# A change to a kernel

A Trainium2 kernel in Tile. Each change is traced through the code before it is run; then its result is given, and at the end why.

## The inputs

From the reference program:

~~~python
D_MODEL = 1024
BATCH = 1
SEQ = 512
DEPTH = 2
GRID_W = 64
CTX_LEN = 256
HEAD_DIM = 64
ROPE_THETA = 10000.0
Q_BLOCK = 128
RMS_EPS = 1e-6
H_A = 8
NOPE_A = 64
ROPE_A = 32
V_A = 64
Q_LORA = 384
KV_LORA = 256
H_B = 8
KV_B = 2
G_B = H_B // KV_B
AB_IN = Q_LORA + KV_LORA + ROPE_A + H_B * HEAD_DIM + 2 * KV_B * HEAD_DIM
AB_OUT = H_A * V_A + H_B * HEAD_DIM
H_C = 16
WIN_R = 8
WIN_C = 16
C_WIDTH = H_C * HEAD_DIM
N_GROUPS = 4
EXPERTS_PER_GROUP = 8
N_EXPERTS = N_GROUPS * EXPERTS_PER_GROUP
TOP_K = 2
D_EXPERT = 512
MOE_BLOCK = 128
N_EVEN = (DEPTH + 1) // 2
N_ODD = DEPTH // 2
kernel_name = "hybrid_mla_gqa_natten_hmoe_prefix_dit"
_drawn_inputs = setup_inputs
def setup_inputs(seed: int = 0) -> dict:
    key = jax.random.key(seed)
    ks = jax.random.split(key, 32)
    def nrm(k, shape, scale):
        return jax.random.normal(k, shape, jnp.float32) * scale
    def gain(k, shape):
        return 1.0 + nrm(k, shape, 0.1)
    D = D_MODEL
    return {
        "x": nrm(ks[0], (BATCH, SEQ, D), 1.0),
        "c": nrm(ks[1], (BATCH, D), 1.0),
        "ctx": nrm(ks[2], (BATCH, CTX_LEN, D), 1.0),
        "c_ctx": nrm(ks[3], (D,), 1.0),
        "w_ada": nrm(ks[4], (DEPTH, D, 6 * D), 0.02),
        "b_ada": nrm(ks[5], (DEPTH, 6 * D), 0.02),
        "norm_mix": gain(ks[6], (DEPTH, D)),
        "norm_ffn": gain(ks[7], (DEPTH, D)),
        "norm_final": gain(ks[8], (D,)),
        "ab_w_in": nrm(ks[9], (N_EVEN, D, AB_IN), D ** -0.5),
        "ab_w_out": nrm(ks[10], (N_EVEN, AB_OUT, D), AB_OUT ** -0.5),
        "mla_q_norm": gain(ks[11], (N_EVEN, Q_LORA)),
        "mla_w_q_up": nrm(ks[12], (N_EVEN, Q_LORA, H_A * (NOPE_A + ROPE_A)), Q_LORA ** -0.5),
        "mla_kv_norm": gain(ks[13], (N_EVEN, KV_LORA)),
        "mla_w_kv_up": nrm(ks[14], (N_EVEN, KV_LORA, H_A * (NOPE_A + V_A)), KV_LORA ** -0.5),
        "gqa_q_norm": gain(ks[15], (N_EVEN, HEAD_DIM)),
        "gqa_k_norm": gain(ks[16], (N_EVEN, HEAD_DIM)),
        "na_w_in": nrm(ks[17], (N_ODD, D, 3 * C_WIDTH), D ** -0.5),
        "na_w_out": nrm(ks[18], (N_ODD, C_WIDTH, D), C_WIDTH ** -0.5),
        "na_rpb": nrm(ks[19], (N_ODD, H_C, 2 * WIN_R - 1, 2 * WIN_C - 1), 0.1),
        "moe_w_rg": nrm(ks[20], (DEPTH, D, N_GROUPS), D ** -0.5),
        "moe_b_rg": nrm(ks[21], (DEPTH, N_GROUPS), 0.01),
        "moe_w_re": nrm(ks[22], (DEPTH, D, N_EXPERTS), D ** -0.5),
        "moe_b_re": nrm(ks[23], (DEPTH, N_EXPERTS), 0.01),
        "moe_w_gate": nrm(ks[24], (DEPTH, N_EXPERTS, D, D_EXPERT), D ** -0.5),
        "moe_w_up": nrm(ks[25], (DEPTH, N_EXPERTS, D, D_EXPERT), D ** -0.5),
        "moe_w_down": nrm(ks[26], (DEPTH, N_EXPERTS, D_EXPERT, D), D_EXPERT ** -0.5),
    }
def setup_inputs(seed=0):
    import zlib
    import numpy as np
    out = dict(_drawn_inputs(seed))
    spreads = {}
    factors = {'norm_mix': 3.024,
     'mla_q_norm': 5.839,
     'mla_kv_norm': 3.243,
     'gqa_q_norm': 6.833,
     'gqa_k_norm': 6.488,
     'na_rpb': 8.0,
     'moe_b_rg': 24.976,
     'moe_b_re': 4.228}
    for name, (base, spread) in spreads.items():
        noise = np.random.default_rng([zlib.crc32(name.encode()), seed]).standard_normal(out[name].shape)
        drawn = base * np.exp(spread * noise) if base else spread * noise
        out[name] = __import__('jax').numpy.asarray(drawn.astype(out[name].dtype))
    for name, factor in factors.items():
        out[name] = (out[name] * factor).astype(out[name].dtype)
    return out
~~~

## The kernel

This version passes the check below. Parts that the changes do not touch are left out, as marked.

~~~python
from contextlib import ExitStack
import concourse.bass as bass
import concourse.tile as tile
from concourse import mybir
from concourse._compat import with_exitstack
from concourse.masks import make_identity
F32 = mybir.dt.float32
F32R = mybir.dt.float32r
BF16 = mybir.dt.bfloat16
I32 = mybir.dt.int32
U32 = mybir.dt.uint32
AF = mybir.ActivationFunctionType
OP = mybir.AluOpType
# ... lines 14 to 21 left out
BIG = 1.0e30
@with_exitstack
def block_kernel(ctx: ExitStack, tc: tile.TileContext, A: dict, out: bass.AP):
    nc = tc.nc
    psum = ctx.enter_context(tc.tile_pool(name="psum", bufs=2, space=PSUM))
    cp = ctx.enter_context(tc.tile_pool(name="consts", bufs=1, reuse_waits="tile"))
    dp = ctx.enter_context(tc.tile_pool(name="dram", bufs=1, space=DRAM))
    sm = ctx.enter_context(tc.tile_pool(name="small", bufs=2, reuse_waits="tile"))
    sw = ExitStack()
    wp = sw.enter_context(tc.tile_pool(name="wslots", bufs=1, reuse_waits="tile"))
# ... lines 32 to 46 left out
    mm = nc.tensor.matmul
    act = nc.scalar.activation
    V = nc.vector
# ... lines 50 to 66 left out
    V.tensor_scalar(sg, sg, 1.0, None, op0=OP.add)
# ... lines 68 to 82 left out
        def tile(self, shape, dt, name, bufs=1):
            if name not in self.d:
                n = 1
                for i in shape[1:]:
                    n *= i
                vs = [self.t[:, self.n + i * n:self.n + i * n + n] for i in range(bufs)]
                if len(shape) == 3:
                    vs = [v.rearrange("p (a b) -> p a b", a=shape[1]) for v in vs]
                self.n += n * bufs
                self.d[name] = [0, vs]
            d = self.d[name]
            d[0] += 1
            return d[1][(d[0] - 1) % len(d[1])]
# ... lines 96 to 148 left out
        V.tensor_tensor(t, y, y, op=OP.mult)
        V.tensor_tensor(t, t, v, op=OP.mult)
        V.tensor_scalar(t, t, -0.5, 1.5, op0=OP.mult, op1=OP.add)
        V.tensor_tensor(y, y, t, op=OP.mult)
# ... lines 153 to 166 left out
    def norm_tile(l, pool, t, x, bufs=2):
        sq = pool.tile([128, 1024], F32, name="sq", bufs=1)
        ss = sm.tile([128, 1], F32, name="ss")
        act(sq, x, AF.Square, accum_out=ss)
        r = rsqrt_mean(ss, D, 1, "rn")
        dg = pool.tile([128, 128], F32, name="dg", bufs=bufs)
        V.tensor_scalar(dg, idf, r, None, op0=OP.mult)
# ... lines 174 to 199 left out
        V.tensor_tensor(dst_lo, src, dst_hi.bitcast(F32), op=OP.subtract)
# ... lines 201 to 343 left out
    def av_units(h, oT, pp):
# ... lines 345 to 347 left out
        if h.local is None:
            def unit(i):
# ... lines 350 to 352 left out
                if i < 2:
                    for hf in range(2):
                        mm(h.ps[64 * hf:64 * hf + 64, 0:128], h.V(i), h.PT["c", i][:, 128 * hf:128 * hf + 128],
                           start=False, stop=(i == 1), skip_group_check=True)
            for i in (5, 0, 1, 2, 3, 4):
                units.append([lambda i=i: unit(i)])
        else:
            def cunit(i):
                for hf in range(2):
                    mm(h.ps[64 * hf:64 * hf + 64, 0:256], h.V(i), h.PT["c", i][:, 256 * hf:256 * hf + 256],
                       start=False, stop=(i == 1), skip_group_check=True)
            def lunits(parts):
                for j, hf, a, b, start in parts:
                    q0 = max(0, j - 1) * 128
                    mm(h.ps[64 * hf:64 * hf + 64, a - 256 * hf:b - 256 * hf], h.V(2 + j),
                       h.PT[j][:, a - q0:b - q0], start=start, stop=False, skip_group_check=True)
# ... lines 369 to 373 left out
        w = 192 if h.local is None else 128
        def sums():
            b, first, last = h.batch
            if first:
                b.ps = psum.tile([128, 512], F32, tag="m1", name="ps_sum", bufs=1)
            row = 2 * h.dst[0] + h.dst[1]
            for g in range(4):
                mm(b.ps[32 * g:32 * g + 32, :w], ehot[:, 31 - row:63 - row], h.acc[:, g * w:(g + 1) * w],
                   start=first, stop=last, skip_group_check=True)
        def evac():
            c, r = h.dst
# ... lines 385 to 391 left out
    def norm_units(b, oT, pn, pp, selh):
        w = b.w
        def inv():
# ... lines 395 to 399 left out
            b.R = pn.tile([128, 2, 4 * w], F32R, name="invd", bufs=1)
            for a in range(2):
                nc.gpsimd.tensor_tensor(b.R[:, a].rearrange("p (g n) -> p g n", g=4),
                                        x[:, 1 + a, None, :w].to_broadcast([128, 4, w]),
                                        grp[:, :, None].to_broadcast([128, 4, w]), op=OP.mult)
        def pair(c):
            n = 2 * w if w == 192 else 4 * w
            for c0 in range(0, 4 * w, n):
                ps = P("a")
                for a in range(2):
                    mm(ps[:, :n], selh[:, 2 * c:2 * c + 2, :].rearrange("p h d -> p (h d)"), b.R[:, a, c0:c0 + n],
# ... lines 411 to 413 left out
    def run_heads(heads, prep, oT, pp, pn, extra=None, filler=None, begun=False, third=None):
# ... lines 415 to 434 left out
        for i in range(n):
# ... lines 436 to 449 left out
            with tc.high_priority():
                for j in range(6):
                    run(au, j)
                due.append((sums, heads[i]))
# ... lines 454 to 461 left out
            if i == 3:
                nc.gpsimd.tensor_copy(selh, sel32[:, 0:16, None].to_broadcast([128, 16, 64]))
# ... lines 464 to 477 left out
    pq = st1.enter_context(tc.tile_pool(name="l0p", bufs=2, reuse_waits="tile"))
# ... lines 479 to 482 left out
    pws = sws.enter_context(tc.tile_pool(name="l0s", bufs=1, reuse_waits="tile", side="right"))
# ... lines 484 to 504 left out
    def w_raw(k, c0, width, eng=nc.gpsimd):
        st = pws.tile([128, 768], F32, name="wps", bufs=4)
        eng.dma_start(st[:, :width], A["w_in0"][k * 128:(k + 1) * 128, c0:c0 + width])
        return st
    W0 = [pq.tile([128, 4, 2, 768], F32R, tag="wpa", name="wpa", bufs=1)]
    raws = []
    def w_parts(ks, c0, width):
        for k in ks:
            st = raws.pop(0) if raws else w_raw(k, c0, width)
            w = W0[k // 4][:, k % 4]
            split(w[:, 0, :width], w[:, 1, :width], st[:, :width])
    def w_first(ks):
        raws.extend(w_raw(k, 672, 768, nc.sync) for k in ks)
    def proj_part(t, pss, pieces, ks):
        for k in ks:
            for a, b, s, e in ((0, 0, k == 0, False), (0, 1, False, False), (1, 0, False, k == 7)):
                for ps, (p0, p1) in zip(pss, pieces):
                    mm(ps[:, :p1 - p0], hT[:, a, k, t * 128:(t + 1) * 128], W0[k // 4][:, k % 4, b, p0:p1], start=s, stop=e)
# ... lines 523 to 527 left out
    def ada_ahead():
        while ada_q and len(ada_pend) < 2:
            l, j = ada_q.pop(0)
            ada_pend.append((l, j, ada_load(l, j)))
    def ada_pump():
# ... lines 533 to 535 left out
        if ada_pend:
            ada_fin.append(ada_step(*ada_pend.pop(0)))
# ... lines 538 to 561 left out
    W0.append(pq.tile([128, 4, 2, 768], F32R, tag="wpb", name="wpb", bufs=1))
# ... lines 563 to 590 left out
    def proj_group(c0, width, pieces, evac, early=None, fill=None, begun=()):
# ... lines 592 to 595 left out
        for t in range(6):
            if fill and 1 <= t < 5:
                fill(t + 1)
            pss = begun[t] if t < len(begun) else proj_ps(pieces)
            if t >= len(begun):
                proj_part(t, pss, pieces, range(4))
            if left:
                left()
            proj_part(t, pss, pieces, range(4, 8))
            left = evac(t, pss)
# ... lines 606 to 611 left out
    def rope_tok(dst, t, nh, npair, cos, sin, pool):
        v = t.rearrange("p (h i two) -> p h i two", h=nh, two=2)
        o = dst.rearrange("p (h i two) -> p h i two", h=nh, two=2)
        c = cos[:, None, :].to_broadcast([128, nh, npair])
        s = sin[:, None, :].to_broadcast([128, nh, npair])
# ... lines 617 to 626 left out
    def evac_g(t, pss):
        a, b = pss
        sq = pq.tile([128, 640], F32, name="sqg", bufs=1)
        act(sq[:, 0:512], a, AF.Square)
        act(sq[:, 512:640], b[:, 0:128], AF.Square)
        ss = sm.tile([128, 10], F32, name="ssg")
        V.reduce_sum(ss, sq.rearrange("p (h d) -> p h d", d=64), axis=AX.X)
        r = rsqrt_mean(ss, 64, 10, "rg")
        act(vG[:, t, :], b[:, 128:256], AF.Copy)
        q = pq.tile([128, 640], F32, name="qraw", bufs=1) if t >= 2 else qtok[:, t, :]
        V.tensor_tensor(q[:, 0:512].rearrange("p (j s d) -> p s j d", s=2, d=64),
                        a.rearrange("p (s j d) -> p s j d", s=2, d=64),
                        r[:, 0:8].rearrange("p (s j) -> p s j", s=2)[:, :, :, None].to_broadcast([128, 2, 4, 64]),
                        op=OP.mult)
        V.tensor_tensor(q[:, 512:640].rearrange("p (h d) -> p h d", d=64),
                        b[:, 0:128].rearrange("p (h d) -> p h d", d=64),
                        r[:, 8:10, None].to_broadcast([128, 2, 64]), op=OP.mult)
        V.tensor_tensor(q, q, grow, op=OP.mult)
        if t >= 2:
            rope_tok(qtok[:, t, :], q, 10, 32, trig[:, t - 2, 0:32], trig[:, t - 2, 32:64], pq)
    def evac_m(t, pss):
        a, b = pss
        sq = pq.tile([128, 640], F32, name="sqg", bufs=1)
        ss = sm.tile([128, 2], F32, name="ssm")
        act(sq[:, 0:384], a[:, :384], AF.Square, accum_out=ss[:, 0:1])
        act(sq[:, 384:640], b[:, :256], AF.Square, accum_out=ss[:, 1:2])
        V.tensor_scalar(ss[:, 1:2], ss[:, 1:2], 384.0 / 256.0, None, op0=OP.mult)
        r = rsqrt_mean(ss, 384, 2, "rm")
# ... lines 655 to 683 left out
    def tok_to_T(src_cols, fn, spans=SPANS, rs=(0, 1), tag="a"):
        for (t0, nt, c0) in spans:
            ps = P(tag)
            n = nt * 128
            for i in range(nt):
# ... lines 689 to 694 left out
    def early():
        sws.close()
        pe = sk.enter_context(tc.tile_pool(name="l0e", bufs=1, reuse_waits="tile", side="right"))
        pe0.append(pe)
        E = pe.tile([128, 3, 2, 768], F32R, tag="A0", name="KQ0")
        KT.extend(E[:, i] for i in range(2))
        QT.append(E[:, 2])
        for x in KT + QT:
            nc.gpsimd.tensor_copy(x[:, 1, :], zeros.to_broadcast([128, 768]))
        def key_ones():
            for i in range(2):
                m = 64 - 64 * i
                nc.gpsimd.tensor_copy(KT[i][m:m + 1, 1, :], ones[m:m + 1].to_broadcast([1, 768]))
# ... lines 708 to 729 left out
    def keep_pool(st, n):
        kept[n] = st.enter_context(tc.tile_pool(name="w" + n, bufs=1, reuse_waits="tile", side="right"))
    keep_pool(sA, "A")
    oT = kept["A"].tile([128, 8, 768], F32, tag="A1", name="oT")
# ... lines 734 to 773 left out
    for i in range(8):
# ... lines 775 to 781 left out
        h.V = (lambda c, g=hd // 4: vG[:, c, g * 64:(g + 1) * 64])
        h.dst = (4 + hd // 2, hd % 2)
        heads.append(h)
    for i in range(8):
# ... lines 786 to 791 left out
        h.V = (lambda c, i=i: vM[:, c, i * 64:(i + 1) * 64])
        h.dst = (i // 2, i % 2)
        heads.append(h)
# ... lines 795 to 803 left out
    def prep0(i):
        h = heads[i]
        if i < 8:
# ... lines 807 to 815 left out
            if i >= 2:
                t = i - 2
                ps = P("a")
                for kk in range(2):
                    mm(ps, cT[:, 3 + kk, t * 128:(t + 1) * 128], wv[:, kk, :], start=(kk == 0), stop=(kk == 1))
# ... lines 821 to 829 left out
        if m % 2 == 0:
            w = wk_t[m // 2]
            pss = [(P("a"), 0, 256), (P("a"), 256, 512)]
            for kk in range(2):
                for ps, c0, n in pss:
                    mm(ps[:, :n], w[:, kk, :], cT[:, 3 + kk, c0:c0 + n], start=(kk == 0), stop=(kk == 1))
            for ps, c0, n in pss:
# ... lines 837 to 843 left out
        for k in range(3):
            for a, b in ((0, 0), (0, 1), (1, 0)):
                for ps, cols in ((pc_[:, :256], slice(0, 256)), (pl_, slice(256, 768))):
                    mm(ps, wP[a][:, k], cP[k][b][:, cols], start=(k == 0 and a == 0 and b == 0), stop=(k == 2 and a == 1))
# ... lines 848 to 866 left out
    def routing_consts(pool):
# ... lines 868 to 876 left out
        c["iota"] = pool.tile([128, 192], F32, name="iota")
        nc.gpsimd.iota(c["iota"], pattern=[[1, 192]], base=0, channel_multiplier=0,
                       allow_small_or_imprecise_dtypes=True)
        c["tok1"] = pool.tile([128, 6], F32, name="tok1")
        nc.gpsimd.iota(c["tok1"], pattern=[[128, 6]], base=1, channel_multiplier=1,
                       allow_small_or_imprecise_dtypes=True)
        c["dst"] = [pool.tile([128, 6], F32, name=f"dst{k}") for k in range(2)]
        V.tensor_scalar(c["dst"][0], c["tok1"], 2.0, -1.0, op0=OP.mult, op1=OP.add)
        V.tensor_scalar(c["dst"][1], c["tok1"], 2.0, None, op0=OP.mult)
        c["qoff"] = pool.tile([128, 1], F32, name="qoff")
        V.memset(c["qoff"][0:64], -2.0)
        V.memset(c["qoff"][64:128], -1.0)
        c["qoff4"] = pool.tile([128, 1], F32, name="qoff4")
        for g in range(4):
            V.memset(c["qoff4"][32 * g:32 * g + 32], float(g - 4))
        return c
    RC = routing_consts(cp)
    class Lay:
        pass
    def mixer_out(l, sx, oT, o_close, tiles, order, norm, x_load, wraw, raw_close, pump, nearly, nslots, early=(),
                  keep=(), lo_slot=None, freed=(), last_freed=None, xs=lambda: []):
        sw = ExitStack()
        pw = sw.enter_context(tc.tile_pool(name=f"ow{l}", bufs=1, reuse_waits="tile", side="right"))
# ... lines 900 to 924 left out
        def product(t, j0=0, j1=8):
            if j0 == 0:
                pss[t] = [P("s" if t % 2 == 0 else "a") for _ in range(2)]
            for j in range(j0, j1):
                k = order[j]
                for a, b, s, e in ((0, whi[k], j == 0, False), (0, wlo[k], False, False), (1, whi[k], False, j == 7)):
                    for i, ps in enumerate(pss[t]):
                        last = mm(ps, ots[t][:, a, k, :], b[:, i * 512:(i + 1) * 512], start=s, stop=e)
            return last
        pss = {}
# ... lines 935 to 944 left out
        px = sx.enter_context(tc.tile_pool(name=f"X{l}", bufs=1, reuse_waits="tile"))
# ... lines 946 to 949 left out
        S = Lay()
        S.l = l
        S.se = ExitStack()
        S.early = early
        S.NX, S.NZ, S.N3 = 2, 2, 2 - l
        S.tiles = tiles
        nt = S.nt = len(tiles)
        ntok = S.ntok = nt * 128
        hbuf = S.hbuf = dp.tile([ntok, 1024], F32, name=f"hbuf{l}")
        S.ybuf = dp.tile([ntok * 4, 512], F32, name=f"ybuf{l}")
        S.xres = dp.tile([ntok, 1024], F32, name=f"xres{l}")
        X = {}
        S.g2 = []
        for w in range(2 if l == 0 else 1):
            g = px.tile([128, 512], F32, name=f"g2_{w}")
            g4 = px.tile([128, 256], F32, name=f"g24_{w}")
            for d, n in ((g, 2), (g4, 4)):
                p, f = 128 // n, 1024 // n
                for q in range(n):
                    nc.sync.dma_start(d[p * q:p * q + p, :], rowsD[l][6 + w:7 + w, f * q:f * q + f].to_broadcast([p, f]))
            S.g2.append((g, g4))
        rank_all = S.rank = px.tile([128, nt, 2], F32, name="rank_all")
        oh_all = S.eidx = px.tile([128, nt, 2], F32, name="e_all")
        wt_all = S.wt = px.tile([128, nt, 2], F32, name="wt_all")
        so = ExitStack()
        pb = so.enter_context(tc.tile_pool(name=f"ob{l}", bufs=1, reuse_waits="tile"))
        sr = so.enter_context(tc.tile_pool(name=f"or{l}", bufs=2, reuse_waits="tile"))
# ... lines 977 to 983 left out
        def router(w):
# ... lines 985 to 988 left out
            for a, b, c in ((0, 4, 0), (4, 36, 8)):
                V.tensor_tensor(wm[:, :, c:c + b - a], wr[:, :, a:b],
                                ab[l][:, 1, :, w:w + 1].to_broadcast([128, 8, b - a]), op=OP.mult)
            ps = P("m")
            for k in range(8):
                mm(ps[0:1, :36], mods[l][:, 24 + k, w:w + 1], wr[:, k, :], start=(k == 0), stop=(k == 7))
# ... lines 995 to 997 left out
            mm(ps[:, :36], one, bs, start=True, stop=True)
# ... lines 999 to 1001 left out
        rows = {}
        def row(t, q):
            w = tiles[t][1]
            if (w, q) not in rows:
                rows[w, q] = pb.tile([128, 1024], F32, name=f"row{q}")
                row_load(nc.sync, rows[w, q], l, q, w)
            return rows[w, q]
        cntps = psum.tile([128, 512], F32, tag="v0", name="cntps", bufs=1)
        tabps = psum.tile([128, 512], F32, tag="v1", name="tabps", bufs=1)
        Ob = [pb.tile([128, 32], BF16, name=f"Ob{t}") for t in range(nt)]
        first_tab = [True]
        def finish(t, pss):
            x, (c0, w) = X[t], tiles[t]
            g1 = row(t, 0)
            h = pb.tile([128, 1024], F32, name="h", bufs=2 - l)
            u = h
            for i, ps in enumerate(pss):
# ... lines 1019 to 1026 stand in the diff
            for half in range(2):
                ps = P(tag)
                for c in range(4):
# ... lines 1030 to 1035 stand in the diff
            return lambda: choose(t, x, h, ss, pl, w)
        def choose(t, x, h, ss, pl, w):
            r = rsqrt_mean(ss, D, 1, "rn")
# ... lines 1039 to 1046 stand in the diff
            if t >= nt - 2:
                with tc.issue_after(st.ins):
                    pump(1 + l if t == nt - 1 else 1)
            m8 = sr.tile([128, 8], F32, name="m8")
            i8 = sr.tile([128, 8], U32, name="i8")
            V.max(m8, lg[:, 0:8])
            V.max_index(i8, m8, lg[:, 0:8])
            rt = sr.tile([128, 16], F32, name="rt")
            V.tensor_copy(rt[:, 0:1], i8[:, 0:1])
            ng = sr.tile([128, 1], F32, name="ng")
            V.tensor_scalar(ng, m8[:, 0:1], -1.0, None, op0=OP.mult)
            ex = sr.tile([128, 4], F32, name="ex")
            act(ex, lg[:, 0:4], AF.Exp, bias=ng, accum_out=rt[:, 1:2])
            V.reciprocal(rt[:, 2:3], rt[:, 1:2])
            oh = sr.tile([128, 4], F32, name="oh")
            V.tensor_scalar(oh, RC["iota"][:, 0:4], rt[:, 0:1], None, op0=OP.is_equal)
            le = sr.tile([128, 8, 4], F32, name="le")
            V.tensor_tensor(le, lg[:, 8:40].rearrange("p (g e) -> p e g", e=8),
                            oh[:, None, :].to_broadcast([128, 8, 4]), op=OP.mult)
            ls = sr.tile([128, 8], F32, name="ls")
            V.reduce_sum(ls, le, axis=AX.X)
            ma = sr.tile([128, 8], F32, name="ma")
            ia = sr.tile([128, 8], U32, name="ia")
# ... lines 1070 to 1072 left out
            l2 = sr.tile([128, 8], F32, name="l2")
            V.tensor_scalar(l2, RC["iota"][:, 0:8], rt[:, 3:4], -3.0e38, op0=OP.is_equal, op1=OP.mult)
            V.tensor_tensor(l2, l2, ls, op=OP.add)
            mb = sr.tile([128, 8], F32, name="mb")
            ib = sr.tile([128, 8], U32, name="ib")
# ... lines 1078 to 1080 left out
            e2 = sr.tile([128, 4], F32, name="e2")
# ... lines 1082 to 1087 left out
            V.tensor_tensor(wt[:, 1:2], wt[:, 0:1], e2[:, 1:2], op=OP.mult)
            ei = oh_all[:, t, :]
            V.scalar_tensor_tensor(ei, rt[:, 0:1].to_broadcast([128, 2]), 8.0, rt[:, 3:5], op0=OP.mult, op1=OP.add)
            O = [sr.tile([128, 32], F32, name=f"O{k}") for k in range(2)]
            for k in range(2):
                V.tensor_scalar(O[k], RC["iota"][:, 0:32], ei[:, k:k + 1], None, op0=OP.is_equal)
            V.tensor_tensor(Ob[t], O[0], O[1], op=OP.add)
            pr = P("m")
            for j in range(t):
# ... lines 1097 to 1123 stand in the diff
                x_load(t, nc.sync, X[t])
        for q in range(3 if l == 0 else 1):
            row(0, q)
            if q == 0:
                residual(0)
        residual(1)
        pump(nearly + len(freed))
        router(tiles[0][1])
        left = None
        for t in range(nt):
            if t > 0:
                product(t, 0, 2)
                left = finish(t - 1, pss[t - 1])
                if t == nt - 1 and l == 0:
                    for j in (2, 4, 6, 8):
                        if j > 2:
                            product(t, j - 2, j)
                        wslots.append(pw.tile([128, 4096], F32, tag=f"w{j - 2}", name="wp"))
                        if j == 2:
                            pump(1)
                    wslots.append(pw.tile([128, 4096], F32, tag="ots", name="wp"))
                else:
                    product(t, 2, 8)
            if t + 2 < nt:
                ot_new(t + 2)
                ot_split(t + 2)
                if t + 3 == nt and last_freed:
                    wslots.append(last_freed())
                    pump(1)
            if t == nt - 1:
                if l == 0:
                    S.se.callback(o_close[0])
                    S.se.callback(sw.close)
                else:
                    sw.close()
                    for f in o_close:
                        f()
                moe_slots(S, nslots, pump, keep, xs)
            if t > 0:
                left()
# ... lines 1164 to 1179 stand in the diff
                V.scalar_tensor_tensor(S.tg[:, 1, b], idx[:, (1, 3, 5, 6)[b], :], float(lim * NC_CTX), gate,
                                       op0=OP.is_lt, op1=OP.mult)
                V.tensor_tensor(S.tg[:, 0, b], gate, S.tg[:, 1, b], op=OP.subtract)
        else:
            V.tensor_copy(S.tg[:, 0, 0:3], tabv[:, :, 2, :])
            V.tensor_copy(S.tg[:, 0, 3], tabps[:, 320:352])
        S.cnt = px.tile([1, 33], I32, name="cnt")
        V.tensor_copy(S.cnt[:, 0:32], cntps[0:1, :32])
        V.reduce_max(S.cnt[:, 32:33], cntps[0:1, :32], axis=AX.X)
        so.close()
        return S
    def w_load(t, i, src, chain=None):
        ds = []
        for j in range(2):
            d = nc.sync.dma_start(t[:, j * 2048:(j + 1) * 2048], src(2 * i + j))
            if chain is not None:
# ... lines 1196 to 1199 left out
            ds.append(d.ins)
        return ds
    def expert_loader(l):
# ... lines 1203 to 1206 left out
        have = {}
        chain = []
        def pump(n):
            ds = []
            for _ in range(n):
# ... lines 1212 to 1217 left out
                have[e, i] = t
            return ds
        return pump, have
    def moe_slots(S, n, pump, keep, xs):
# ... lines 1222 to 1227 left out
        S.xs = [pe_.tile([128, 512], F32, name=f"x{S.l}_{i}") for i in range(S.NX + S.NZ + 1 - len(xs))] + xs
        for x in S.xs:
            nc.gpsimd.memset(x, 0.0)
    def moe(S, pump, have, nextra, ahead=None):
# ... lines 1232 to 1235 left out
        pm = se.enter_context(tc.tile_pool(name=f"moe{l}", bufs=2, reuse_waits="tile", side="right"))
        NX, NZ = S.NX, S.NZ
        N3 = S.N3
        xes, xzs, x3s = S.xs[:NX], S.xs[NX:NX + NZ], S.xs[NX + NZ:]
        for i in range(1, N3):
            x3s.append(pm.tile([128, 512], F32, name=f"x3_{i}", bufs=1))
            nc.gpsimd.memset(x3s[i], 0.0)
        scat = []
        def gather(dst, idx):
            return nc.gpsimd.indirect_dma_start(
                out=dst, out_offset=None, in_=S.hbuf.rearrange("n (q f) -> (n q) f", q=2),
# ... lines 1247 to 1254 stand in the diff
        E = mybir.EngineType
        queued = {}
        def mark():
            for i in nc.cur_bb.bb.instructions:
                queued[i.engine] = i.name
        def count(e, *engines):
            mark()
            loads, vals = nc.values_load_multi_w_load_instructions(S.cnt[0:1, e:e + 1], engines=engines, min_val=0,
                                                                   max_val=S.ntok)
            for i in loads:
                if i.ins.engine in queued:
                    tc.add_manual_dep(i.ins, queued[i.ins.engine],
                                      mybir.DependencyInfo(mybir.DependencyClass.NoSync, mybir.DependencyReason.DATA),
                                      reason="issue order")
# ... lines 1269 to 1278 stand in the diff
                nc.tensor.transpose(ps[:, c * 128:(c + 1) * 128], src[:, c * 128:(c + 1) * 128], idf)
            xT = (gu_new(z) if z else pm.tile([128, 512], F32, name="xT")).rearrange("p (k n) -> p k n", k=8)
            xv, pv = xT.rearrange("p (q c) n -> p c q n", q=2), ps.rearrange("p (c q n) -> p c q n", c=4, q=2)
            if l == 0:
                act(xv, pv, AF.Copy)
                return xT
            for k in range(8):
                act(xT[:, k, :], pv[:, k % 4, k // 4, :], AF.Identity, scale=ab[l][:, 1, k, 0:1],
                    bias=mods[l][:, 24 + k, 0:1])
            return xT
        def gu_stage(W, *stages):
            res = [(xT, M, 1024 * M // 128, gu, z, P("a")) for xT, z, M, gu in stages]
            for h in range(2):
                w = W[h].rearrange("p (j k f) -> p j k f", j=2, k=4)
                for xT, M, N, gu, z, ps in res:
                    for k in range(4):
                        for g in range(128 // M):
                            f = (g * N) % 512
                            mm(ps[M * g:M * g + M, :N], xT[:, 4 * h + k, :M], w[:, (g * N) // 512, k, f:f + N],
                               start=(h == 0 and k == 0), stop=(h == 1 and k == 3))
            out = []
            for xT, M, N, gu, z, ps in res:
                out.append(gu or gu_new(z))
# ... lines 1302 to 1305 left out
        def h_view(hT, M):
            return hT[:, :4 * M].rearrange("p (c n) -> p c n", c=4)
        def h_stage(gu, M=64, hT=None):
            ps = P("s")
            n = M // 16
# ... lines 1311 to 1313 left out
            if hT is None:
                hT = pm.tile([128, 256], F32, name="hTe")
            hv = hT[:, :4 * M].rearrange("p (h c n) -> p c h n", c=n, h=4 // n)
            act(hv, pv[:, 0], AF.Silu)
            V.tensor_tensor(hv, hv, pv[:, 1], op=OP.mult)
            return h_view(hT, M)
        def d_stage(W, gates, idx, hT, free=True, M=64, y=None):
            wd = W[2].rearrange("p (k f) -> p k f", k=4)
            n = 128 // M
            N = 1024 // n
            g2 = [g[n // 4] for g in S.g2]
            if l == 0:
                gt = pm.tile([128, 512], F32, name="gt", bufs=1)
                act(gt[:, :N], g2[0], AF.Copy, scale=gates[0])
                V.scalar_tensor_tensor(gt[:, :N], g2[1], gates[1], gt[:, :N], op0=OP.mult, op1=OP.add)
            ps = P("v")
            for c in range(4):
                for g in range(n):
                    mm(ps[M * g:M * g + M, :N], hT[:, c, :], wd[:, c, g * N:g * N + N], start=(c == 0), stop=(c == 3))
            if y is None:
                y = pm.tile([128, 512], F32, name="y", bufs=3)
            if l == 0:
                V.tensor_tensor(y[:, :N], ps[:, :N], gt[:, :N], op=OP.mult)
            else:
                V.scalar_tensor_tensor(y[:, :N], ps[:, :N], gates[0], g2[0], op0=OP.mult, op1=OP.mult)
            st = nc.gpsimd.indirect_dma_start(
                out=S.ybuf.rearrange("n (q f) -> (n q) f", q=n // 2),
                out_offset=bass.IndirectOffsetOnAxis(ap=idx, axis=0),
                in_=y[:, :N], in_offset=None, bounds_check=S.ntok * 2 * n - 1, oob_is_err=False)
            if free:
                for o in scat:
                    tc.declare_no_dep(st.ins, o.ins, reason="each slot has its own rows")
                scat.append(st)
        def gates(b, e):
            return [S.tg[:, w, b, e:e + 1] for w in range(2)]
        def gu_all(e, xT):
            W = [have[e, i] for i in range(2)]
            hz = [pm.tile([128, 256], F32, name=f"hTe{i}") for i in range(2)]
            few = f"few{l}_{e}"
            tc.mark_branch_hint_location(few, "LikelyTaken", engines=[E.PE])
            gu = gu_stage(W, (xT, "", 64, None))[0]
            mark()
            rv = count(e, E.PE, E.Activation, E.DVE)
            def more(src, M, h):
                h_stage(gu_stage(W, (x_stage(src, "z"), "z", M, None))[0], M, h)
            with tc.If(rv > 64, label=few):
                with tc.If(rv > 96) as big:
                    more(xzs[e % NZ], 64, hz[0])
                    with tc.If(rv > 128):
                        more(x3s[e % N3], 64, hz[1])
                with big.Else():
                    more(xzs[e % NZ], 32, hz[0])
            return gu, hz
        def more_out(e, hz):
            W = [have[e, i] for i in range(3)]
            yz = pm.tile([128, 512], F32, name="yz", bufs=1)
# ... lines 1370 to 1380 stand in the diff
            rh = pm.tile([128, 4], F32, name="ovh", bufs=1)
            cc = pm.tile([128, 2], F32, name="ovc", bufs=1)
            V.memset(cc, 0.0)
            with tc.For_i(0, NE, 1) as e:
                ce = nc.values_load(S.cnt[0:1, bass.ds(e, 1)], min_val=0, max_val=S.ntok)
                with tc.If(ce > 192):
                    for i in range(3):
                        w_load(W[i], i, lambda n: A["we"][l, bass.ds(e, 1), n].rearrange("o p f -> (o p) f"))
                    V.memset(cc[:, 1:2], 192.0)
                    with tc.For_i(192, ce, 64):
                        ps = P("m")
                        n = 0
                        for t in range(S.nt):
                            for k in range(2):
                                V.tensor_tensor(rh[:, 3:4], S.rank[:, t, k:k + 1], cc[:, 1:2], op=OP.subtract)
                                for d in range(2):
                                    V.tensor_scalar(R[:, d, :], RC["iota"][:, 0:64], rh[:, 3:4], None,
                                                    op0=OP.is_equal)
                                V.tensor_tensor(rh[:, 3:4], S.eidx[:, t, k:k + 1], cc[:, 0:1], op=OP.is_equal)
                                for c, v in enumerate((RC["tok1"][:, t:t + 1], RC["dst"][k][:, t:t + 1],
                                                       S.wt[:, t, k:k + 1])):
                                    V.tensor_tensor(rh[:, c:c + 1], v, rh[:, 3:4], op=OP.mult)
                                mm(ps[:, 0:3], R.rearrange("p d r -> p (d r)"), rh[:, 0:3], start=(n == 0),
                                   stop=(n == 2 * S.nt - 1))
                                n += 1
                        f = pm.tile([128, 4], F32, name="ovf", bufs=1)
                        V.tensor_scalar(f[:, 0:2], ps[:, 0:2], 2.0, RC["qoff"], op0=OP.mult, op1=OP.add)
                        V.tensor_scalar(f[:, 2:4], f[:, 0:2], 0.0, 16384.0, op0=OP.is_lt, op1=OP.mult)
                        ix = pm.tile([128, 2], I32, name="ovi", bufs=1)
# ... lines 1410 to 1412 left out
                        if l == 0:
                            V.scalar_tensor_tensor(g[:, 1:2], f[:, 1:2], float(4 * NC_CTX), g[:, 0:1],
                                                   op0=OP.is_lt, op1=OP.mult)
                            V.tensor_tensor(g[:, 0:1], g[:, 0:1], g[:, 1:2], op=OP.subtract)
                        gather(x3s[0], ix[:, 0:1])
                        hT = h_stage(gu_stage(W, (x_stage(x3s[0], "z"), "z", 64, None))[0])
                        d_stage(W, (g[:, 0:1], g[:, 1:2]), ix[:, 1:2], hT, free=False)
                        V.tensor_scalar(cc[:, 1:2], cc[:, 1:2], 64.0, None, op0=OP.add)
                V.tensor_scalar(cc[:, 0:1], cc[:, 0:1], 1.0, None, op0=OP.add)
        for e in range(NX):
            fetch1(e, (lambda: pump(1)) if e == 1 else None)
            if e < NZ:
                fetch2(e)
        pump(len(wslots) - slot_i[0])
        for e in range(N3):
            fetch3(e)
        hz = {}
        gu, hz[0] = gu_all(0, x_stage(xes[0]))
        wslots.extend(have[0, i] for i in range(2))
        pump(2)
        fetch1(NX)
        xT = x_stage(xes[1])
        fetch1(NX + 1)
        fetch2(NZ)
        fetch3(N3)
        for e in range(NE):
            x2 = x_stage(xes[(e + 2) % NX]) if e + 2 < NE else None
            h0 = h_stage(gu)
            mark()
            if e + 1 < NE:
                gu, hz[e + 1] = gu_all(e + 1, xT)
                wslots.extend(have[e + 1, i] for i in range(2))
                pump(2)
            if e + NX + 2 < NE:
                fetch1(e + NX + 2)
            if e + NZ + 1 < NE:
# ... lines 1449 to 1455 stand in the diff
            wslots.append(have[e, 2])
            pump(1)
            if ahead and e == NE - 3:
                ahead()
        wslots[:] = [have[NE - 1, i] for i in range(3)]
        rv = nc.values_load(S.cnt[0:1, 32:33], min_val=0, max_val=S.ntok)
        with tc.If(rv > 192):
            rest()
        se.close()
    def combiner(S, behind=None):
# ... lines 1466 to 1468 left out
        S.X = {}
# ... lines 1470 to 1477 left out
        def tile_(t):
            yt = yts[t]
            if t == 0:
                ln_exp_behind(act(sm.tile([128, 1], F32, name="one"), yt[:, 0, 0:1], AF.Copy))
            for j in range(2):
                (V if j == 1 or t < 2 else nc.gpsimd).tensor_tensor(S.X[t], S.X[t], yt[:, j], op=OP.add)
            if t + 3 < S.nt:
# ... lines 1485 to 1487 left out
        if behind:
            with tc.issue_after(d.ins):
                behind()
# ... lines 1491 to 1495 left out
    def kslot(n, i, shape=(128, 4096), dt=F32, room=4096):
# ... lines 1497 to 1502 left out
        d = "abcd"[:len(shape) - 1]
        return t.rearrange(f"p ({' '.join(d)}) -> p {' '.join(d)}", **dict(zip(d, shape[1:])))
# ... lines 1505 to 1511 left out
    def v_load(halves=(0,)):
        for half in halves:
            t = kslot("A", 1) if half else kfull["A", 0][:, 0:4096]
            nc.sync.dma_start(t, A["w_v1"][half])
            vraw.append(t.rearrange("p (k f) -> p k f", k=8))
# ... lines 1517 to 1524 left out
    def v_split(dst, raw):
        for k in range(8):
            split(dst[0][:, k, :], dst[1][:, k, :], raw[:, k, :])
# ... lines 1528 to 1535 left out
    def v_proj(t, half):
        ps = P("v")
        for k in range(8):
            for n, (a, b) in enumerate(PASSES):
                mm(ps, hT[:, a, k, t * 128:(t + 1) * 128], Wv[half][b][:, k, :], start=(k == 0 and n == 0),
# ... lines 1541 to 1543 left out
    px = st0.enter_context(tc.tile_pool(name="l1x", bufs=2, reuse_waits="tile"))
    comb, close = combiner(S0, lambda: v_load((1,)))
    dg = {}
    for t in range(7):
        if t < 6:
            comb(t)
            dg[t] = norm_tile(1, px, t, S0.X[t])
            if t >= 2:
                nc.sync.dma_start(xbuf[(t - 2) * 128:(t - 1) * 128, :], S0.X[t])
        if t > 0:
            fill_tile(1, px, t - 1, hT, S0.X[t - 1], dg[t - 1])
# ... lines 1555 to 1567 left out
    pw1 = st1.enter_context(tc.tile_pool(name="l1w", bufs=1, reuse_waits="tile", side="right"))
    Wv.append([pw1.tile([128, 8, 512], F32R, name=f"wv{i}") for i in range(2)])
# ... lines 1570 to 1584 left out
    for i in range(4):
        q = pk.tile([128, 2, 512], F32R, name=f"Q1_{i}")
        k = pk.tile([128, 2, 768], F32R, name=f"K1_{i}")
        QK1.append((q, k))
# ... lines 1589 to 1593 left out
    def products(ps, j, c0, n):
        def one(k, i):
            a, b = PASSES[i]
            mm(ps[:, :n], wqk[:, j, b, k, :], hT[:, a, k, c0:c0 + n], start=(k == 0 and i == 0), stop=(k == 7 and i == 2))
# ... lines 1598 to 1607 left out
    def k_groups(p):
# ... lines 1609 to 1613 left out
        def last():
# ... lines 1615 to 1618 left out
        return (products(pc, 1, 0, 256) + [lambda: done(pc, 0, 256)],
                products(pl, 1, 256, 512) + [lambda: done(pl, 256, 512), last])
# ... lines 1621 to 1641 left out
    for i in range(16):
# ... lines 1643 to 1649 left out
        h.V = (lambda c, i=i: V1[:, c, i * 64:(i + 1) * 64])
        h.dst = (i // 2, i % 2)
        h.local = ()
        heads1.append(h)
# ... lines 1654 to 1660 left out
    def extra1(i):
# ... lines 1662 to 1664 left out
        wO.append(sO.enter_context(tc.tile_pool(name="l1r", bufs=1, reuse_waits="tile", side="right")))
        wraw1.append(wO[0].tile([128, 4096], F32, tag="r", name="raw"))
        wraw1.append(kslot("B", 0))
# ... lines 1668 to 1683 left out
    last = {}
    def last_rows():
        for t in range(4):
            last[t] = S1.early[1][:, t * 1024:(t + 1) * 1024]
            nc.sync.dma_start(last[t], S1.xres[t * 128:(t + 1) * 128, :])
        last["n"] = S1.early[0][:, 0:1024]
        nc.sync.dma_start(last["n"], bass.AP(tensor=A["nfin"].tensor, offset=A["nfin"].offset, ap=[[0, 128], [1, 1024]]))
    moe(S1, pump1, have1, 1, last_rows)
    with tc.tile_pool(name="fin", bufs=1, reuse_waits="tile", side="right") as pf:
# ... lines 1693 to 1697 left out
        def add(t):
            x = last[t]
            if t == 0:
                ln_exp_behind(act(sm.tile([128, 1], F32, name="one"), ys[0, 0][:, 0:1], AF.Copy))
# ... lines 1702 to 1704 left out
        for t in range(4):
            if t + 1 < 4:
                add(t + 1)
            x, o = last[t], ys[t, 0]
            ss = sm.tile([128, 1], F32, name="ss")
            act(ys[t, 1], x, AF.Square, accum_out=ss)
            r = rsqrt_mean(ss, D, 1, "rn")
            for h in range(2 if t == 3 else 1):
                c = slice(h * 512, h * 512 + 512) if t == 3 else slice(0, 1024)
                V.scalar_tensor_tensor(o[:, c], x[:, c], r, last["n"][:, c], op0=OP.mult, op1=OP.mult)
# ... lines 1715 to 1727 left out
def _window_index():
# ... lines 1729 to 1737 left out
    return dict(first=kind(0, 0), prev=kind(1, 0), mid=kind(1, 1), next=kind(1, 2), last=kind(3, 3))
def _rows(a):
    return a.reshape(8, 64, -1).transpose(1, 0, 2).reshape(512, -1)
def layout(inputs):
# ... lines 1742 to 1778 left out
    idx = _window_index()
    tab = np.concatenate([g["na_rpb"][0].reshape(16, 465), np.full((16, 1), -BIG, np.float32)], 1)
    o["rpbA"] = f(np.stack([tab[:, idx[n]] for n in ("first", "prev", "mid", "next", "last")], 2))
    o["rpbB"] = f(np.stack([tab[:, idx[n].T] for n in ("first", "next", "mid", "prev", "last")], 2))
    return o
def kernel(**inputs):
# ... lines 1785 to 1789 left out
    for name, a in layout(inputs).items():
        arrays[f"in_{name}_dram"] = a
        args[name] = nc.dram_tensor(f"in_{name}_dram", a.shape, mybir.dt.from_np(a.dtype), kind="ExternalInput").ap()
# ... lines 1793 to 1798 left out
~~~

## The check

Each version is built for the chip and then run in the instruction-level simulator with its race detector on. The run must end, and the outputs must be finite and agree with the reference within bounds. A version can fail by a data race, a semaphore race, a deadlock, NaN or inf, wrong values, a read of memory that it has not written, or a refusal by the build. The simulator fills memory that was never written with NaN and refuses most reads of bytes that still belong to an earlier tile. Tile gives a tile its slot at its first write; tiles of one tag take their slots in the order in which the code first writes them, while other ready work may be reordered; a deadlock over slots is found when the kernel is built. The race detector takes semaphore waits and drains, with what follows from them, as order. Queue order serves between TensorE's matmuls and transposes, except in the row-tile case below; on another engine it does not order a compute instruction's write after an earlier compute instruction's read, whatever the distance. It also counts as data races, when nothing orders them, two engines on one PSUM bank and 32-partition quadrant, reads included; two matmuls from different row tiles of one tiling mode into one bank and quadrant; and two Pool instructions in which different Q7 cores both read or both write the same 16 partitions, the cores being counted from each operand's start partition. A wait on an engine's compute instruction covers its earlier compute instructions. Most reads of SBUF or PSUM bytes last written under another tensor's name are refused, padding included.

## Change 1, to the kernel above

~~~diff
--- before.py
+++ after.py
@@ -1019,8 +1019,6 @@
                 s = slice(i * 512, (i + 1) * 512)
                 V.tensor_tensor(u[:, s], ps, g1[:, s], op=OP.mult)
                 V.tensor_tensor(x[:, s], x[:, s], u[:, s], op=OP.add)
-            ss = sm.tile([128, 1], F32, name="ss")
-            act(u, x, AF.Square, accum_out=ss)
             nc.gpsimd.dma_start(S.xres[t * 128:(t + 1) * 128, :], x)
             hTr = pb.tile([128, 8, 128], F32, name="hTr", bufs=1)
             tag = "m" if t < nt - 1 else ("a" if t % 2 == 0 else "s")
@@ -1030,6 +1028,10 @@
                     k = half * 4 + c
                     nc.tensor.transpose(ps[:, c * 128:(c + 1) * 128], x[:, k * 128:(k + 1) * 128], idf)
                 act(hTr[:, half * 4:half * 4 + 4, :], ps.rearrange("p (c n) -> p c n", c=4), AF.Copy)
+            ss = sm.tile([128, 1], F32, name="ss")
+            act(u, x, AF.Square, accum_out=ss)
+            if l == 0:
+                V.tensor_tensor(u, x, row(t, 1), op=OP.mult)
             pl = P(tag)
             for k in range(8):
                 mm(pl[:, :40], hTr[:, k, :], wrm[w][:, k, :], start=(k == 0), stop=(k == 7))
@@ -1039,8 +1041,7 @@
             lg = sr.tile([128, 40], F32, name="lg")
             V.scalar_tensor_tensor(lg, pl[:, :40], r, brm[w], op0=OP.mult, op1=OP.add)
             if l == 0:
-                V.scalar_tensor_tensor(h, x, r, row(t, 1), op0=OP.mult, op1=OP.mult)
-                V.tensor_tensor(h, h, row(t, 2), op=OP.add)
+                nc.gpsimd.scalar_tensor_tensor(h, h, r, row(t, 2), op0=OP.mult, op1=OP.add)
             else:
                 act(h, x, AF.Copy, scale=r)
             st = nc.sync.dma_start(hbuf[t * 128:(t + 1) * 128, :], h)
@@ -1097,27 +1098,49 @@
                 mm(pr[:, :32], RC["ones"], Ob[j], start=(j == 0), stop=False)
             mm(pr[:, :32], RC["tri"], Ob[t], start=(t == 0), stop=True)
             mm(cntps[0:1, :32], RC["ones"][:, 0:1], Ob[t], start=(t == 0), stop=(t == nt - 1))
+            rks, rhs = [], []
+            last = t == nt - 1
             for k in range(2):
                 rk = rank_all[:, t, k:k + 1]
                 tmp = sr.tile([128, 32], F32, name="tmp")
                 V.tensor_tensor_reduce(tmp, pr[:, :32], O[k], 1.0, 0.0, OP.mult, OP.add, rk)
-                R = sr.tile([128, 3, 2, 64], F32, name="Rk")
-                V.tensor_scalar(R, RC["iota"].rearrange("p (b o r) -> p b o r", b=3, o=1).to_broadcast([128, 3, 2, 64]),
-                                rk, None, op0=OP.is_equal)
-                R4 = sr.tile([128, 4, 32], F32, name="R4")
-                V.tensor_scalar(R4, RC["iota"][:, None, 64:96].to_broadcast([128, 4, 32]), rk, None, op0=OP.is_equal)
-                rh = sr.tile([128, 3, 32], F32, name="rh")
+                R = sr.tile([128, 2, 64], F32, name=f"R0_{k}")
+                V.tensor_scalar(R, RC["iota"][:, None, 0:64].to_broadcast([128, 2, 64]), rk, None, op0=OP.is_equal)
+                rh = sr.tile([128, 3, 32], F32, name=f"rh{k}")
                 V.tensor_scalar(rh[:, 0], O[k], RC["tok1"][:, t:t + 1], None, op0=OP.mult)
                 V.tensor_scalar(rh[:, 1], O[k], RC["dst"][k][:, t:t + 1], None, op0=OP.mult)
                 V.tensor_scalar(rh[:, 2], O[k], wt[:, k:k + 1], None, op0=OP.mult)
-                last = (t == nt - 1 and k == 1)
-                st = first_tab[0]
-                first_tab[0] = False
-                for b in range(3):
-                    mm(tabps[:, 96 * b:96 * b + 96], R[:, b].rearrange("p d r -> p (d r)"),
-                       rh.rearrange("p a e -> p (a e)"), start=(st and b == 0), stop=last, skip_group_check=True)
-                mm(tabps[:, 288:352], R4.rearrange("p g r -> p (g r)"), rh[:, 1:3].rearrange("p a e -> p (a e)"),
-                   start=False, stop=last, skip_group_check=True)
+                mm(tabps[:, 0:96], R.rearrange("p d r -> p (d r)"), rh.rearrange("p a e -> p (a e)"),
+                   start=(t == 0 and k == 0), stop=(last and k == 1), skip_group_check=True)
+                rks.append(rk)
+                rhs.append(rh)
+            if last:
+                S.tab0 = px.tile([128, 2, 32], I32, name="tab0")
+                index(S.tab0, tabps[:, 0:64].rearrange("p (c e) -> p c e", c=2), 0)
+            for k in range(2):
+                R = sr.tile([128, 2, 2, 64], F32, name="Rk")
+                V.tensor_scalar(R, RC["iota"][:, 64:192].rearrange("p (b o r) -> p b o r", b=2, o=1)
+                                .to_broadcast([128, 2, 2, 64]), rks[k], None, op0=OP.is_equal)
+                R4 = sr.tile([128, 4, 32], F32, name="R4")
+                V.tensor_scalar(R4, RC["iota"][:, None, 64:96].to_broadcast([128, 4, 32]), rks[k], None,
+                                op0=OP.is_equal)
+                for b in range(2):
+                    mm(tabps[:, 96 * b + 96:96 * b + 192], R[:, b].rearrange("p d r -> p (d r)"),
+                       rhs[k].rearrange("p a e -> p (a e)"), start=False, stop=(last and k == 1),
+                       skip_group_check=True)
+                mm(tabps[:, 288:352], R4.rearrange("p g r -> p (g r)"), rhs[k][:, 1:3].rearrange("p a e -> p (a e)"),
+                   start=False, stop=(last and k == 1), skip_group_check=True)
+        big = sr.tile([128, 7, 32], F32, name="big", bufs=1)
+        idx = sr.tile([128, 7, 32], F32, name="idx", bufs=1)
+        def index(dst, rows, c, last=None):
+            n = dst.shape[1]
+            m = n - (last is not None)
+            v = idx[:, c:c + m, :] if len(rows.shape) == 3 else idx[:, c:c + m, :].rearrange("p (b c) e -> p b c e", c=2)
+            V.tensor_scalar(v, rows, 2.0, RC["qoff"], op0=OP.mult, op1=OP.add)
+            if last is not None:
+                V.tensor_scalar(idx[:, c + m, :], last, 4.0, RC["qoff4"], op0=OP.mult, op1=OP.add)
+            V.tensor_scalar(big[:, c:c + n], idx[:, c:c + n], 0.0, 16384.0, op0=OP.is_lt, op1=OP.mult)
+            V.tensor_tensor(dst, idx[:, c:c + n], big[:, c:c + n], op=OP.add)
         def residual(t):
             if t < nt:
                 X[t] = pb.tile([128, 1024], F32, name="x", bufs=2)
@@ -1164,16 +1187,11 @@
                 if tiles[t][1] not in wrm:
                     router(tiles[t][1])
                 residual(t + 1)
-        finish(nt - 1, pss[nt - 1])()
-        big = sr.tile([128, 7, 32], F32, name="big", bufs=1)
-        idx = sr.tile([128, 7, 32], F32, name="idx", bufs=1)
+        with tc.high_priority():
+            finish(nt - 1, pss[nt - 1])()
         tabv = tabps[:, 0:288].rearrange("p (b c e) -> p b c e", b=3, c=3)
-        V.tensor_scalar(idx[:, 0:6, :].rearrange("p (b c) e -> p b c e", b=3), tabv[:, :, 0:2, :], 2.0, RC["qoff"],
-                        op0=OP.mult, op1=OP.add)
-        V.tensor_scalar(idx[:, 6, :], tabps[:, 288:320], 4.0, RC["qoff4"], op0=OP.mult, op1=OP.add)
-        V.tensor_scalar(big, idx, 0.0, 16384.0, op0=OP.is_lt, op1=OP.mult)
-        S.tab = px.tile([128, 7, 32], I32, name="tab")
-        V.tensor_tensor(S.tab, idx, big, op=OP.add)
+        S.tab = px.tile([128, 5, 32], I32, name="tab")
+        index(S.tab, tabv[:, 1:3, 0:2, :], 2, tabps[:, 288:320])
         S.tg = px.tile([128, 2, 4, 32], F32, name="tg")
         if l == 0:
             for b, gate, lim in [(b, tabv[:, b, 2, :], 4) for b in range(3)] + [(3, tabps[:, 320:352], 8)]:
@@ -1247,8 +1265,8 @@
                 in_offset=bass.IndirectOffsetOnAxis(ap=idx, axis=0),
                 bounds_check=S.ntok * 2 - 1, oob_is_err=False)
         def fetch1(e, behind=None):
-            g = gather(xes[e % NX], S.tab[:, 0, e:e + 1])
-            for d in behind()[1 - l:] if behind else ():
+            g = gather(xes[e % NX], S.tab0[:, 0, e:e + 1])
+            for d in behind() if behind else ():
                 tc.add_manual_dep(d, g.ins.name,
                                   mybir.DependencyInfo(mybir.DependencyClass.Sync, mybir.DependencyReason.DATA),
                                   reason="the tokens are wanted first")
@@ -1269,10 +1287,10 @@
             return vals[0]
         def fetch2(e):
             with tc.If(count(e, E.Pool) > 64):
-                gather(xzs[e % NZ], S.tab[:, 2, e:e + 1])
+                gather(xzs[e % NZ], S.tab[:, 0, e:e + 1])
         def fetch3(e):
             with tc.If(count(e, E.Pool) > 128):
-                gather(x3s[e % N3], S.tab[:, 4, e:e + 1])
+                gather(x3s[e % N3], S.tab[:, 2, e:e + 1])
         def x_stage(src, z=""):
             ps = P("m")
             for c in range(4):
@@ -1370,11 +1388,11 @@
             rv = count(e, *((E.PE, E.DVE, E.Pool) + ((E.Activation,) if l == 0 else ())))
             with tc.If(rv > 64):
                 with tc.If(rv > 96) as big:
-                    d_stage(W, gates(1, e), S.tab[:, 3, e:e + 1], h_view(hz[0], 64), y=yz)
+                    d_stage(W, gates(1, e), S.tab[:, 1, e:e + 1], h_view(hz[0], 64), y=yz)
                     with tc.If(rv > 128):
-                        d_stage(W, gates(2, e), S.tab[:, 5, e:e + 1], h_view(hz[1], 64), y=yz)
+                        d_stage(W, gates(2, e), S.tab[:, 3, e:e + 1], h_view(hz[1], 64), y=yz)
                 with big.Else():
-                    d_stage(W, gates(3, e), S.tab[:, 6, e:e + 1], h_view(hz[0], 32), M=32, y=yz)
+                    d_stage(W, gates(3, e), S.tab[:, 4, e:e + 1], h_view(hz[0], 32), M=32, y=yz)
         def rest():
             W = [wslots[i] for i in range(3)]
             R = pm.tile([128, 2, 64], F32, name="ovR", bufs=1)
@@ -1449,7 +1467,7 @@
                 fetch2(e + NZ + 1)
             if e + N3 + 1 < NE:
                 fetch3(e + N3 + 1)
-            d_stage([have[e, i] for i in range(3)], gates(0, e), S.tab[:, 1, e:e + 1], h0)
+            d_stage([have[e, i] for i in range(3)], gates(0, e), S.tab0[:, 1, e:e + 1], h0)
             mark()
             more_out(e, hz.pop(e))
             xT = x2
~~~

### Trace

1. The hunks, in order.
 - finish, first hunk: removes the early `ss` tile and Square.
 - finish, second hunk: puts both after the transposes, and for l == 0 adds `V.tensor_tensor(u, x, row(t, 1))` into `u`, which is `h`.
 - choose, h: for l == 0 two Vector ops become one `nc.gpsimd.scalar_tensor_tensor` on `h`, `r`, `row(t, 2)`.
 - choose, tables: the rank table is built in two passes, with `sr` tags `R0_0`, `R0_1`, `rh0`, `rh1`, a smaller `Rk`, PSUM `tabps`, a new `S.tab0`, and a helper `index`.
 - tail: the last finish and choose go under `tc.high_priority()`; `S.tab` becomes 5 rows.
 - fetch1: reads `S.tab0` and takes all of `behind()`.
 - fetch2, fetch3, more_out, d_stage: new table rows.

2. finish. Does anything read `u` between the old place of Square and the new one? The ps·g1 product in `u` is read by the add into `x` before the transposes. The DMA to `S.xres` and the transposes read `x` only. Square then overwrites `u` with x², the accumulator goes to `ss`, and for l == 0 Vector overwrites `u` with x·row1. Scalar and Vector both write `h`, and Tile orders that pair from its access history. `ss` is written before `return lambda: choose(t, x, h, ss, pl, w)` hands it on.

3. `row(t, 1)` now runs in finish. `row{q}` has one slot in `pb`, so a change of `w` reloads it. Could the reload hit a row still wanted? In the loop, `left()` for t-1 runs before the next trip's `finish(t)`, so choose(t-1) has already used row 2, and row 1's last user is the multiply in finish(t-1). The load waits on those readers. For t = 0 the rows come from `for q in range(3 if l == 0 else 1): row(0, q)`. The first reader always follows the load under the same tile name.

4. Arithmetic of h. Old: (x·r)·row1 + row2. New: (x·row1)·r + row2, with op0 mult and op1 add. These agree up to rounding. Router logits come from `hTr` and `pl`, so routing does not move. For l == 1, `act(h, x, AF.Copy, scale=r)` still overwrites x².

5. Is the Pool operation legal? Its operands are `h` in `pb`, `r` from the rsqrt helper and `row2` in `pb`. The latter two stand in SBUF, provided that the helper, whose tile lines are left out, gives an SBUF result; it served before as an activation scale and a Vector scalar. None is PSUM, which the Trainium skill bars from GpSimd. Each operand starts at partition 0, so core k handles its own 16 partitions for reads and writes alike. The in-place access is element for element. The skill does not list this operation for Pool; it does say that elementwise work there is slower, not forbidden. The remaining risk is builder support.

6. The `tabps` accumulation flags. At t = 0, k = 0 the first matmul writes columns 0:96 with start, which clears the bank's bits on all four quadrants. Next k = 1 adds to 0:96. Then, for k = 0, 96:192, 192:288 and 288:352 find clear bits and overwrite; k = 1 adds. A middle trip (t = 2) has no start and adds everywhere. At t = nt-1 the same happens, with stop on k = 1. The Trainium skill states for PSUM that a first matmul clears bits, over the whole bank on the quadrants it writes, and that later groups on disjoint columns overwrite. Only one start exists, issued first, so no partial sum is lost. `first_tab` is merely unused.

7. Shapes. `R0_k` is [128,2,64] from iota 0:64. `Rk` is [128,2,2,64] from iota 64:192 with b=2, o=1, r=64. Destinations are 96b+96 to 96b+192, hence 96:192 and 192:288. `R4` from 64:96 gives 128 rows, with 64 columns at 288:352. All equal the old layout.

8. The mid-stream read. At the last t, `index` reads `tabps[:, 0:64]` on Vector after six finished block-0 updates for nt = 6 with two k each, that is 12 matmuls. Then TensorE writes other columns of the same bank. Could these collide? The Tile tracker serializes any same-bank pair of two engines within a tensor, so the later matmuls wait for the read and the read waits for the matmuls. A synchronized read in mid-group is permitted on the hardware. Columns 0:64 receive no update afterwards.

9. `index` itself. First call: n = 2, m = 2, three-dimensional rows, idx[0:2], big[0:2], dst [128,2,32]. Second: n = 5, m = 4, idx[2:6] viewed as [128,2,2,32], row 6 from the 32-row table, big[2:7], dst [128,5,32]. All seven rows of idx are written before `tg` reads idx[1], [3], [5], [6]. The function and its tiles are bound before `choose` is first called, so the closure resolves. Inside `choose`, `last` is local and `st` is no longer rebound.

10. Table users. Old rows 0,1 become tab0 0,1; old 2,3,4,5,6 become tab 0,1,2,3,4. fetch2 uses 0, fetch3 uses 2, more_out uses 1, 3 and 4, d_stage uses tab0 row 1. No printed user keeps an old number.

11. Slots and space. `tab0` 256 B plus `tab` 640 B equals the old 896 B. In `sr`, with two buffers: R0 adds 2048, rh goes from 768 to 1536, Rk from 3072 to 2048; the net is +1792 B per partition. The total cannot be formed from the printed lines. Within one trip each tag is written once, except `Rk`, `R4` and `tmp`, twice on two slots. `rh0` and `rh1` remain live until the second pass and have separate tags, so no tile waits for itself.

12. fetch1. For l == 0 both halves of the weight load now wait on gather g; before, only the second did. Does g need that load? g reads `hbuf` and `S.tab0` and writes a cleared `xes` slot, none fed by it, and the load is created after g. The edge points one way and no cycle appears.

13. High priority changes choice among ready instructions, not dependencies or first-write order within a tag. The pump keeps its `issue_after` edge to `st`, which depends only on earlier work. No ring of waits follows from the printed lines.

14. Weighing. No certain fault was found. The riskiest new access is the Vector read of `tabps` between matmuls on its bank, closed by bank-level serialization and by the single start at `start=(t == 0 and k == 0)`. What stays open is 1792 B of extra `sr` space and Pool support for `nc.gpsimd.scalar_tensor_tensor`, both of which would be build refusals. The forecast is that the version passes.

Verdict before the run: it passes the check (chance of passing: 77 in 100).

### Result

The version was refused by the build.

~~~text
ValueError: I-4813: Engine Pool is invalid for TensorScalarPtr instruction. Must be DVE. A scalar_tensor_tensor runs only on the Vector engine (DVE), and the compiler refuses the program. Use nc.vector.scalar_tensor_tensor
  line 1523, in block_kernel: S0 = mixer_out(0, pX0, oT, (o0.close,), tiles0, (4, 5, 6, 7, 0, 1, 2, 3), norm, x0_load,
  line 1186, in mixer_out: left()
  line 1038, in <lambda>: return lambda: choose(t, x, h, ss, pl, w)
  line 1044, in choose: nc.gpsimd.scalar_tensor_tensor(h, h, r, row(t, 2), op0=OP.mult, op1=OP.add)
~~~

## Trying a fix

Steps 5 and 14 left Pool support open, and the build settles it. A `scalar_tensor_tensor` runs only on the Vector engine. The traceback goes from `left()` through the lambda into `choose`, in the call with `l` = 0, to `nc.gpsimd.scalar_tensor_tensor(h, h, r, row(t, 2), ...)`. Change 1 set it off when it moved that arithmetic from `V` to Pool. Operands and partitions play no part. The repair has to compute h·r + row 2 with a legal instruction. Giving the same fused call to `V` keeps the multiply by row 1 in `finish` and still leaves one operation in `choose`; splitting it for Pool would add an instruction. The other printed `nc.gpsimd` compute calls are `tensor_tensor`, `tensor_copy`, `memset` and `iota`, so the slip stands here only.

~~~diff
--- before.py
+++ after.py
@@ -1042,5 +1042,5 @@
             V.scalar_tensor_tensor(lg, pl[:, :40], r, brm[w], op0=OP.mult, op1=OP.add)
             if l == 0:
-                nc.gpsimd.scalar_tensor_tensor(h, h, r, row(t, 2), op0=OP.mult, op1=OP.add)
+                V.scalar_tensor_tensor(h, h, r, row(t, 2), op0=OP.mult, op1=OP.add)
             else:
                 act(h, x, AF.Copy, scale=r)
~~~

The same call on Vector is a form that the passing kernel already used, with a per-partition `r` and an SBUF row. The in-place read and write of `h` match element for element, and Tile orders it after the multiply and before the store to `hbuf`. No tile is added. The refusal came while the code was still being traced, so it may hide a space refusal from the net 1792 B in `sr`, or a fault in `index` or the changed load order. These look less likely than a pass. Chance of passing: 82 in 100.

The patched version was refused by the build.

~~~text
ValueError: Not enough space for pool "or0" with 10.4375 kb per partition, max_allocated=0 in MemoryType.SB. There was 9.75 kb per partition left
  Pool allocated at kernel.py:976
  line 1813, in kernel: block_kernel(tc, args, out)
~~~

### A second try, on top of the first

The first fault is gone, and a space refusal that it hid now shows, the one that steps 11 and 14 left open. Pool `or0`, which is `sr`, asks for 10.4375 kb, or 10688 B per partition, and 9.75 kb, or 9984 B, are left: 704 B short. Two slots per name give 2048 B for the new `R0_0` and `R0_1`, and `rh0` and `rh1` take 1536 B against 768 B; `Rk` falls from 3072 B to 2048 B. The net is 1792 B, so the pool held 8896 B before. No `R0` tile is wanted after its own matmul, so both may share one name and its two slots, which saves 1024 B. Both `rh` tiles live into the second pass, so each keeps its name but needs one slot, saving 768 B. The first saving alone closes `or0`. Both together restore the old total, needed because the room for `or1` is not printed.

~~~diff
--- before.py
+++ after.py
@@ -1105,7 +1105,7 @@
                 tmp = sr.tile([128, 32], F32, name="tmp")
                 V.tensor_tensor_reduce(tmp, pr[:, :32], O[k], 1.0, 0.0, OP.mult, OP.add, rk)
-                R = sr.tile([128, 2, 64], F32, name=f"R0_{k}")
+                R = sr.tile([128, 2, 64], F32, name="R0")
                 V.tensor_scalar(R, RC["iota"][:, None, 0:64].to_broadcast([128, 2, 64]), rk, None, op0=OP.is_equal)
-                rh = sr.tile([128, 3, 32], F32, name=f"rh{k}")
+                rh = sr.tile([128, 3, 32], F32, name=f"rh{k}", bufs=1)
                 V.tensor_scalar(rh[:, 0], O[k], RC["tok1"][:, t:t + 1], None, op0=OP.mult)
                 V.tensor_scalar(rh[:, 1], O[k], RC["dst"][k][:, t:t + 1], None, op0=OP.mult)
~~~

The savings are 1024 + 768 = 1792 B, so `sr` returns to 8896 B, under 9984 B, and `tab0` with `tab` still takes the old 896 B in `px`. The next trip's `rh0` waits for the previous trip's second-pass matmuls, and a third `R0` for the first one's matmul. All of these stand earlier in the code, so no ring of slot waits forms. What remains is a fault first seen in simulation, in the reads of `tabps` or the weight load order. Chance of passing: 84 in 100.

The patched version passed the check.

The run confirms the three edits together; nothing was run on a chip. Both refusals are cured. The patch gives up the Pool placement of the `h` update and the second slot of each `rh` tile; `act` with scale `r`, then `nc.gpsimd.tensor_tensor`, might be another mend of the first refusal; it was not run. The second try calls the 768 B "needed", but 10688 − 1024 = 9664 B already fits the 9984 B of `or0`; no run tested `or1` alone.

## Why change 1 failed

Two rules decide the case. The first comes from the build's message: a `scalar_tensor_tensor` belongs to the Vector engine alone. The kernel before the change kept to it, with both operations on `h` issued through `V`.

The second is space. A pool reserves each tag's largest tile times its buffers, so a new tag (in `sr`, where no `tag=` is given, a new name) adds its own slots even where its tiles are short-lived. With `Rk` and `rh` as single names, `sr` fitted. Taking `R0_0` and `R0_1` out of `Rk` and splitting `rh` into `rh0` and `rh1`, with two buffers each, outgrew the room, which the first refusal hid because it ended the build while `choose` was still being traced.

On a chip. The build refuses this version, so no program exists and nothing reaches a chip.

The trace in hindsight. Step 5 went wrong in its weighing. It asked "Is the Pool operation legal?", checked memory, partitions and aliasing, and took "slower, not forbidden" as leave to issue the instruction, with builder support left only as a remaining risk. Step 14 kept "Pool support" as an open refusal but forecast a pass.

The printed code gave a warning. Every other printed `scalar_tensor_tensor` is a `V.` call, while the compute calls on `nc.gpsimd` are `tensor_copy`, `tensor_tensor`, `memset` and `iota`. The line was thus the kernel's first printed use of this instruction on Pool. That pattern points at the risk without proving it.

Step 11 counted the 1792 B of growth correctly and said that the total could not be formed from the printed lines. The first patched version showed that this growth did not fit. The step could have asked whether the new names needed two slots each: within one trip, `rh0` and `rh1` are each written once, and an `R0` tile ends with its own matmul.

Step 8 has a loose word: "six finished block-0 updates for nt = 6 with two k each" counts six trips, which gives its 12 matmuls. Its conclusion on `tabps` stands.

To carry over. When a change moves an instruction from the Vector engine to Pool, check that this very instruction may run on Pool, not only that its operands lie in SBUF; a `scalar_tensor_tensor` may not. When it also splits a tile name, count the slots of each new name, since one refusal can hide a lack of space.
